# Two-layer trunk with convolution, top-k attention, pooling and gated merges

A Trainium2 kernel in Tile, and a series of changes to it. Each change is traced through the code, then its result is given.

For each of two layers the kernel projects the normalised input with TensorE matmuls whose operands are split into high and low parts, forms pooling, attention and convolution branches, and `merge` gates each branch by a sigmoid built from Tanh before adding it into `acc`. `prep` loads and splits weight units so that `take` finds up to `LOOK = 3` of them prepared, its own included; for blocked pairs of gate columns, `blocks` computes a 2x2 block product from seven multiplications, using the token sums that `build` prepares. All tiles live in pools with fixed slot counts, among them 7 of tag "w", 12 of "b", 4 of "a", 2 of "h" and 4 PSUM tiles of "pj". `Order.read` rebuilds the dependencies from the access patterns, `play` simulates the engines and slots over several passes, and `arrange` chains each engine's instructions in the best order found. Tile adds the semaphores and assigns the slots.

## The inputs

The reference program's inputs, by name, type and shape:

~~~text
x: float32 [1, 512, 1024]
norm_g: float32 [2, 1024]
w_in: float32 [2, 1024, 8776]
conv_w: float32 [2, 3, 512]
w_out_conv: float32 [2, 512, 1024]
q_norm_g: float32 [2, 64]
k_norm_g: float32 [2, 64]
w_out_attn: float32 [2, 512, 1024]
pool_w: float32 [2, 4, 128, 128]
pool_scale: float32 [2, 512]
w_out_pool: float32 [2, 512, 1024]
w_o: float32 [2, 1024, 1024]
~~~

## The kernel

This version passes the check below.

~~~python
import concourse.bass as bass
import concourse.tile as tile
from concourse import mybir
from concourse._compat import with_exitstack
F32 = mybir.dt.float32
F32R = mybir.dt.float32r
AF = mybir.ActivationFunctionType
ALU = mybir.AluOpType
PSUM = bass.MemoryType.PSUM
LAG = 3
QUAD, ATT = 1, 3
FIRST = 2
PASSES = 4
P = 128
S = 512
D = 1024
KT = D // P
DEPTH = 2
NCHUNK = 70 + 3 * 4 + 8
EPS = 1e-6
NEG = -1.0e30
C_COS, C_SIN, C_ID, C_ONE, C_BLK, C_CAU, C_INV, C_EPS, C_END = (
    0, 512, 1024, 1152, 1280, 1408, 1536, 1552, 1553)
V_G, V_CW, V_PS, V_QG, V_KG, V_END = 0, 8, 20, 24, 26, 28
class Order:
    LAT = {"PE": 0.2, "DVE": 0.13, "Activation": 0.14, "Pool": 0.1, "SP": 0.13}
    TO_PE = {"PE": 0.003, "DVE": 0.255, "Activation": 0.27, "Pool": 0.2, "SP": 0.27}
    def lat(self, a, b):
        return self.TO_PE[a] if b == "PE" else self.LAT[a]
    def __init__(self, tc):
        self.tc, self.slot = tc, {}
        self.start = len(tc.nc.cur_bb.bb.instructions)
    def pool(self, pool, name, bufs):
        order = self
        class Pool:
            def tile(self, shape, dtype, *, name, tag=None, bufs=bufs):
                tile = pool.tile(shape, dtype, name=name, **({} if tag is None else dict(tag=tag, bufs=bufs)))
                order.slot[tile.tensor.name if hasattr(tile, "tensor") else tile.name] = (name if tag is None else tag, bufs)
                return tile
        return Pool()
    @staticmethod
    def region(ap):
        t, ap, off = ap.tensor, [list(x) for x in ap.ap], ap.offset
        row = 1
        for n in t.shape[1:]:
            row *= n
        if ap[0][0] != row:
            return t.name, (0, 1 << 30), {0: None}
        p, f = divmod(off, row)
        mask = 1
        for step, n in ap[1:]:
            m = 0
            for i in range(n):
                m |= mask << (i * step)
            mask = m
        return t.name, (p, p + ap[0][1]), mask << f
    def read(self):
        def banks(mask):
            bank = (1 << S) - 1
            return (bank if mask & bank else 0) | (bank << S if mask >> S else 0)
        WHOLE = (1 << 2 * S) - 1
        ops, hist, memo = [], {}, {}
        for inst in self.tc.nc.cur_bb.bb.instructions[self.start:]:
            kind = type(inst).__name__
            if kind == "BassTilePoolBoundary":
                continue
            i = len(ops)
            deps, tiles = set(), []
            acc = []
            for aps, w in ((inst.ins, False), (inst.outs, True)):
                for a in aps:
                    if hasattr(a, "bass_ap"):
                        b = a.bass_ap
                        key = (b.tensor.name, b.offset, tuple(map(tuple, b.ap)))
                        if key not in memo:
                            memo[key] = self.region(b)
                        acc.append((w,) + memo[key])
            acc = [(w, name, ps, banks(mask) if name.split("_")[0] in ("pj", "sc", "pt", "pv") else WHOLE if name.split("_")[0] in ("u",) else mask) for w, name, ps, mask in acc]
            for w, name, (p0, p1), mask in acc:
                tiles.append(name)
                h = hist.setdefault(name, [])
                for j, wj, q0, q1, m in h:
                    one = name[:2] in ("w_", "u_", "uv") and ops[j][0].engine == inst.engine
                    if (w or wj) and (one or p0 < q1 and q0 < p1 and (isinstance(m, dict) or isinstance(mask, dict) or m & mask)):
                        deps.add(j)
            for w, name, (p0, p1), mask in acc:
                h = hist[name]
                if w and not isinstance(mask, dict):
                    h[:] = [x for x in h if not (p0 <= x[2] and x[3] <= p1 and not isinstance(x[4], dict) and (x[4] | mask) == mask)]
                h.append((i, w, p0, p1, mask))
            deps.discard(i)
            ops.append((inst, kind, deps, list(dict.fromkeys(tiles))))
        return ops
    def cost(self, inst, kind):
        def size(a):
            n = 1
            for _, k in a.bass_ap.ap[1:]:
                n *= k
            return n
        aps = [a for a in inst.ins if hasattr(a, "bass_ap")]
        out = inst.outs[0]
        n = size(out)
        psum = any(a.bass_ap.tensor.name.split("_")[0] in ("pj", "sc", "pt", "pv") for a in aps)
        wide = [a for a in aps if size(a) > 1]
        extra = len(aps) > len(wide)
        engine = str(inst.engine).split(".")[-1]
        if kind == "InstMatmult":
            f32 = str(aps[0].dtype).endswith("float32")
            c = (0.0004167 * n + 0.003) * ((4 if n > 128 else 2) if f32 else 1)
            return c, 0.0
        if kind == "InstDMACopy":
            b = n * out.bass_ap.ap[0][1] * 4
            return (0.65 if aps[0].bass_ap.tensor.name in self.slot else 0.48), b / 360e3
        if engine == "Activation":
            return 0.093 - 0.042 * psum + 0.000833 * n + 0.093 * extra, 0.0
        if engine == "Pool":
            return (0.1 if kind == "InstMemset" else 0.1 + 0.0022 * n), 0.0
        if kind in ("InstMax", "InstMatchReplace"):
            return 0.069 + 0.00104 * max(size(a) for a in aps), 0.0
        fast = kind == "InstTensorScalarPtr" and len(wide) == 1 and not psum
        return 0.069 + 0.00104 * n * (0.5 if fast else 1) + 0.061 * extra, 0.0
    def play(self, ops, costs, succ, prio, users):
        import heapq
        n = len(ops)
        engines = sorted({o["e"] for o in ops})
        left = [len(o["deps"]) for o in ops]
        ready = [0.0] * n
        begin, end = [None] * n, [None] * n
        free = dict.fromkeys(engines, 0.0)
        wait = {e: [] for e in engines}
        avail = {e: [] for e in engines}
        live, nexta, uses = {}, {}, {t: len(u) for t, u in users.items()}
        last = dict.fromkeys(users, 0.0)
        has = set()
        dma, table = 0.0, None
        order = {e: [] for e in engines}
        for i in range(n):
            if left[i] == 0:
                heapq.heappush(wait[ops[i]["e"]], (0.0, i))
        events = [0.0]
        releases = []
        done = 0
        t = 0.0
        why = [None] * n
        lastrel = {}
        while done < n:
            if not events:
                break
            t = heapq.heappop(events)
            while events and events[0] <= t + 1e-9:
                heapq.heappop(events)
            while releases and releases[0][0] <= t + 1e-9:
                _, tag, by = heapq.heappop(releases)
                live[tag] -= 1
                lastrel[tag] = by
            again = True
            while again:
                again = False
                for e in engines:
                    while wait[e] and wait[e][0][0] <= t + 1e-9:
                        _, i = heapq.heappop(wait[e])
                        heapq.heappush(avail[e], (prio[i], i))
                    if free[e] > t + 1e-9 or not avail[e]:
                        continue
                    kept, pick = [], None
                    while avail[e]:
                        x = heapq.heappop(avail[e])
                        i = x[1]
                        ok = True
                        need = {}
                        for name, tag, seq, bufs in ops[i]["slots"]:
                            if name in has:
                                continue
                            k = need.get(tag, 0)
                            if nexta.get(tag, 0) + k != seq or live.get(tag, 0) + k >= bufs:
                                ok = False
                                break
                            need[tag] = k + 1
                        if ok:
                            pick = i
                            break
                        kept.append(x)
                    for x in kept:
                        heapq.heappush(avail[e], x)
                    if pick is None:
                        continue
                    i = pick
                    again = True
                    for name, tag, seq, bufs in ops[i]["slots"]:
                        if name in has:
                            continue
                        has.add(name)
                        if live.get(tag, 0) == bufs - 1 and tag in lastrel:
                            why[i] = lastrel[tag]
                        nexta[tag] = nexta.get(tag, 0) + 1
                        live[tag] = live.get(tag, 0) + 1
                    c, x = costs[i]
                    if ops[i]["table"]:
                        if table != ops[i]["table"]:
                            c += 1.3
                            table = ops[i]["table"]
                    begin[i] = t
                    free[e] = t + c
                    if x:
                        a = max(t + c + 0.65, dma)
                        dma = a + x
                        fin = dma + 0.78
                    else:
                        fin = t + c
                    end[i] = fin
                    order[e].append(i)
                    done += 1
                    heapq.heappush(events, free[e])
                    for j in succ[i]:
                        ready[j] = max(ready[j], fin + self.lat(e, ops[j]["e"]))
                        left[j] -= 1
                        if left[j] == 0:
                            heapq.heappush(wait[ops[j]["e"]], (ready[j], j))
                            heapq.heappush(events, max(ready[j], t))
                    for name in ops[i]["tiles"]:
                        if name in uses:
                            uses[name] -= 1
                            last[name] = max(last[name], fin)
                            if uses[name] == 0:
                                heapq.heappush(releases, (last[name] + self.LAT[e], self.slot[name][0], i))
                                heapq.heappush(events, last[name] + self.LAT[e])
        assert done == n, ("stuck", done, n, [(e, [ops[x[1]]["tiles"] for x in avail[e]][:3]) for e in engines])
        return max(end), begin, end, order, why
    def arrange(self, passes=PASSES):
        raw = self.read()
        ops, users, seqs, place = [], {}, {}, {}
        for i, (inst, kind, deps, tiles) in enumerate(raw):
            alloc = []
            for name in tiles:
                if name in self.slot:
                    if name not in users:
                        tag, bufs = self.slot[name]
                        place[name] = tag, seqs.get(tag, 0), bufs
                        seqs[tag] = seqs.get(tag, 0) + 1
                    users.setdefault(name, []).append(i)
                    alloc.append((name,) + place[name])
            table = None
            if kind == "InstActivation":
                f = str(inst.func).split(".")[-1]
                table = {"Exp": "exp", "Tanh": "exp", "Abs_reciprocal_sqrt": "rsqrt"}.get(f)
            ops.append(dict(e=str(inst.engine).split(".")[-1], deps=deps, tiles=tiles, slots=alloc, table=table))
        n = len(ops)
        costs = [self.cost(inst, kind) for inst, kind, _, _ in raw]
        succ = [[] for _ in range(n)]
        for i, o in enumerate(ops):
            for j in o["deps"]:
                succ[j].append(i)
        best = None
        prio = list(range(n))
        for k in range(passes):
            total, begin, end, order, why = self.play(ops, costs, succ, prio, users)
            if best is None or total < best[0]:
                best = (total, order, begin, end)
            need = [0.0] * n
            t = 0.0
            for i in order["PE"]:
                need[i] = t
                t += costs[i][0]
            extra = {}
            for i, w in enumerate(why):
                if w is not None:
                    extra.setdefault(w, []).append(i)
            for i in sorted(range(n), key=lambda i: -begin[i]):
                if ops[i]["e"] == "PE":
                    continue
                e = ops[i]["e"]
                s = [need[j] - self.lat(e, ops[j]["e"]) for j in succ[i] + extra.get(i, [])]
                c, x = costs[i]
                need[i] = (min(s) if s else t) - c - (x + 1.43 if x else 0)
            prio = [float(i) if ops[i]["e"] == "PE" else need[i] for i in range(n)]
        for e, seq in best[1].items():
            for a, b in zip(seq, seq[1:]):
                self.tc.add_manual_dep(raw[b][0], raw[a][0].name,
                                       mybir.DependencyInfo(mybir.DependencyClass.NoSync, mybir.DependencyReason.DATA),
                                       reason="order")
@with_exitstack
def trunk(ctx, tc, xT, wst, vecs, cst, outT):
    nc = tc.nc
    order = Order(tc)
    pool = lambda name, bufs, **kw: order.pool(ctx.enter_context(tc.tile_pool(name=name, bufs=bufs, **kw)), name, bufs)
    xp = pool("xp", 1)
    wp = pool("wp", 3)
    bp = pool("bp", 12)
    wk = pool("wk", 7)
    cp = pool("cp", 1)
    sm = pool("sm", 4)
    pp = pool("pp", 4, space=PSUM)
    dp = pool("dp", 1, space=bass.MemoryType.DRAM)
    dve, act, pe, gp = nc.vector, nc.scalar, nc.tensor, nc.gpsimd
    xp.tile([P, 32], F32, name="gap")
    ct = cp.tile([P, C_END], F32, name="ct")
    vt = cp.tile([P, DEPTH, V_END], F32, name="vt")
    cos, sin = ct[:, C_COS:C_COS + S], ct[:, C_SIN:C_SIN + S]
    ident = ct[:, C_ID:C_ID + P]
    cau = ct[:, C_CAU:C_CAU + P]
    eps = ct[:, C_EPS:C_EPS + 1]
    uid = [0]
    def nm(s):
        uid[0] += 1
        return f"{s}_{uid[0]}"
    def W(dt=F32, n=S):
        return wk.tile([P, n], dt, tag="w", name=nm("w"))
    def A():
        return wk.tile([P, S], F32, tag="a", name=nm("a"), bufs=4)
    def big(dt=F32R):
        return bp.tile([P, 4, S], dt, tag="b", name=nm("b"))
    def pj():
        return pp.tile([P, S], F32, tag="pj", name=nm("pj"), bufs=4)
    def sc():
        return pp.tile([P, S], F32, tag="sc", name=nm("sc"), bufs=2)
    def pt():
        return pp.tile([P, 4, P], F32, tag="pt", name=nm("pt"), bufs=1)
    def pv():
        return pp.tile([P, S], F32, tag="pv", name=nm("pv"), bufs=1)
    def load(dst, src):
        nc.sync.dma_start(dst, src)
    units = []
    for l in range(DEPTH):
        kinds = _kinds()
        for c, kind in enumerate(kinds):
            if kind == "plain":
                units.append((l, c, 0))
            elif kind == "blocks":
                units += [(l, c, 1), (l, c, 2), (l, c, 3)]
    wq = {}
    state = {"next": 0, "used": 0}
    LOOK = 3
    def prep(i):
        l, c, part = units[i]
        hi = wp.tile([P, 1024], F32R, tag="whi", name=nm("whi"), bufs=3)
        lo = wp.tile([P, 1024], F32R, tag="wlo", name=nm("wlo"), bufs=3)
        wq[i] = (hi, lo)
        if part == 0:
            raw = wp.tile([P, 1024], F32, tag="raw", name=nm("raw"), bufs=2)
            n = 1024 // (4 if i == 0 else 2 if i < 3 else 1)
            for j in range(0, 1024, n):
                p = slice(j, j + n)
                load(raw[:, p], wst[l, c, :, p])
                split(hi[:, p], lo[:, p], raw[:, p])
            return
        if part == 1:
            raw = big(F32)
            c0, c1 = (raw[:, 2 * j:2 * j + 2].rearrange("p a b -> p (a b)") for j in range(2))
            load(c0, wst[l, c])
            load(c1, wst[l, c + 1])
            state["raw"] = c0, c1
            split(hi, lo, c0)
            ah, al = (wk.tile([P, S], F32R, tag="a", name=nm("ua"), bufs=4) for _ in range(2))
            split(ah, al, c1[:, S:])
            wq[i] += (ah, al)
            return
        c0, c1 = state["raw"]
        a22, a11, a21, a12 = c0[:, :S], c0[:, S:], c1[:, :S], c1[:, S:]
        u = wk.tile([P, 2, S], F32, tag="h", name=nm("u"), bufs=2)
        if part == 2:
            gp.tensor_tensor(out=u[:, 0], in0=a21, in1=a22, op=ALU.add)
            dve.tensor_tensor(out=u[:, 1], in0=u[:, 0], in1=a11, op=ALU.add)
            state["s2"] = u[:, 1]
        else:
            gp.tensor_tensor(out=u[:, 0], in0=a21, in1=a11, op=ALU.add)
            dve.tensor_tensor(out=u[:, 1], in0=state["s2"], in1=a12, op=ALU.add)
        split(hi, lo, u.rearrange("p a b -> p (a b)"))
    def take():
        i = state["used"]
        state["used"] += 1
        while state["next"] <= min(i + LOOK - 1, len(units) - 1):
            prep(state["next"])
            state["next"] += 1
        return wq.pop(i)
    def evac(out, ps, by):
        dve.tensor_tensor(out=out, in0=ps, in1=by, op=ALU.mult)
    def mm(ps, lhs, rhs, start, stop):
        pe.matmul(ps, lhs, rhs, start=start, stop=stop)
    def transpose(out, src, n=P):
        pe.transpose(out, src, ident if n == P else ident[64:64 + n, 64:64 + n])
    def mm3(ps, lh, ll, rh, rl, start, stop):
        mm(ps, lh, rh, start, False)
        mm(ps, lh, rl, False, False)
        mm(ps, ll, rh, False, stop)
    def split(hi, lo, src, scale=None):
        if scale is None:
            act.activation(hi, src, AF.Copy)
            dve.tensor_tensor(out=lo, in0=src, in1=hi.bitcast(F32), op=ALU.subtract)
        else:
            act.activation(hi, src, AF.Copy, scale=scale)
            dve.scalar_tensor_tensor(lo, src, scale, hi.bitcast(F32), op0=ALU.mult, op1=ALU.subtract)
    def mm2(ps, lhs, src):
        hi, lo = W(F32R), W(F32R)
        split(hi, lo, src)
        mm(ps, lhs, hi, True, False)
        mm(ps, lhs, lo, False, True)
    xh = {}
    def load_x(l, k, xt):
        if k % 4 == 0:
            xh["b"] = big(), big()
        xh[k] = tuple(b[:, k % 4] for b in xh["b"])
        split(*xh[k], xt, vt[:, l, V_G + k:V_G + k + 1])
        sq = A()
        act.activation(sq, xt, AF.Square)
        if k == 0:
            xh["ss"] = xp.tile([P, S], F32, name=nm("ss"), tag="ss")
            gp.tensor_copy(xh["ss"], sq)
        else:
            gp.tensor_tensor(out=xh["ss"], in0=xh["ss"], in1=sq, op=ALU.add)
    def rsqrt(dst, ps, inv_n):
        s, y, h = W(), W(), W()
        dve.tensor_scalar(h, ps, -0.5 * inv_n, -0.5 * EPS, op0=ALU.mult, op1=ALU.add)
        act.activation(y, ps, AF.Abs_reciprocal_sqrt, bias=eps, scale=inv_n)
        dve.tensor_tensor(out=s, in0=y, in1=y, op=ALU.mult)
        dve.tensor_tensor(out=h, in0=h, in1=s, op=ALU.mult)
        dve.scalar_tensor_tensor(dst, h, 1.5, y, op0=ALU.add, op1=ALU.mult)
    xs = dp.tile([KT, P, S], F32, name="xs")
    load(vt, vecs)
    for k in range(KT):
        if k in (0, 2, 4):
            prep(state["next"])
            state["next"] += 1
        if k % 4 == 0:
            xin = big(F32)
        load(xin[:, k % 4], xT[k])
        load_x(0, k, xin[:, k % 4])
    load(ct, cst)
    ob = cp.tile([P, 2, P], F32R, name="ob")
    act.activation(ob.rearrange("p a b -> p (a b)"), ct[:, C_ONE:C_ONE + 2 * P], AF.Copy)
    ones_r, blk_r = ob[:, 0], ob[:, 1]
    def project(src=lambda k: xh[k]):
        hi, lo = take()
        ps = pj()
        for k in range(KT):
            c = slice(k * P, (k + 1) * P)
            mm3(ps, hi[:, c], lo[:, c], *src(k), k == 0, k == KT - 1)
        return ps
    def wavefront(n, src, head):
        ws = [take() for _ in range(n)]
        pss = [pj() for _ in range(n)]
        ks = [range(KT - 1), [KT - 1]]
        order = [(u, k) for k in range(KT) for u in range(n)] if head else [(u, k) for part in ks for u in range(n) for k in part]
        for u, k in order:
            c = slice(k * P, (k + 1) * P)
            mm3(pss[u], ws[u][0][:, c], ws[u][1][:, c], *src(k), k == 0, k == KT - 1)
        return pss
    for l in range(DEPTH):
        ps_ik, pa0, pb0 = wavefront(3, lambda k: xh[k], l == 0)
        raw_ik = W()
        act.activation(raw_ik[:72], ps_ik[:72], AF.Copy)
        def rope(A, B, c, s, gA=None, gB=None):
            t = [W() for _ in range(4)]
            for i, (u, m, g) in enumerate(((A, c, gA), (B, s, gB), (B, c, gB), (A, s, gA))):
                if g is None:
                    dve.tensor_tensor(out=t[i], in0=u, in1=m, op=ALU.mult)
                else:
                    dve.scalar_tensor_tensor(t[i], u, g, m, op0=ALU.mult, op1=ALU.mult)
            dve.tensor_tensor(out=t[0], in0=t[0], in1=t[1], op=ALU.subtract)
            dve.tensor_tensor(out=t[2], in0=t[2], in1=t[3], op=ALU.add)
            return t[0], t[2]
        def halves(A, B, n=P):
            r = []
            for u in (A, B):
                h = wk.tile([P, 2, S], F32R, tag="h", name=nm("h"), bufs=2)
                split(h[:n, 0], h[:n, 1], u[:n])
                r.append(h)
            return r
        def move(pairs):
            for d, u in pairs:
                load(d.bitcast(F32), u.bitcast(F32))
        def stack(A, B):
            st = big()
            hs = halves(A, B)
            move([(st[32 * r:32 * r + 32, j], hs[r % 2][32 * j:32 * j + 32, r // 2]) for j in range(4) for r in range(4)])
            return st
        iq = [stack(*rope(pa0, pb0, cos, sin))]
        rb = xh["ss"]
        ps_r = sc()
        mm2(ps_r, ones_r, rb)
        rsqrt(rb, ps_r, 1.0 / D)
        rc, rs = W(), W()
        dve.tensor_tensor(out=rc, in0=rb, in1=cos, op=ALU.mult)
        dve.tensor_tensor(out=rs, in0=rb, in1=sin, op=ALU.mult)
        pa = project()
        tk = [W() for _ in range(4)]
        for i, (r0, m) in enumerate(((0, rc), (32, rs), (32, rc), (0, rs))):
            dve.tensor_tensor(out=tk[i][:32], in0=raw_ik[r0:r0 + 32], in1=m[r0:r0 + 32], op=ALU.mult)
        iwt = W()
        dve.tensor_tensor(out=iwt[64:72], in0=raw_ik[64:72], in1=rb[64:72], op=ALU.mult)
        dve.tensor_tensor(out=iwt[64:72], in0=iwt[64:72], in1=rb[64:72], op=ALU.mult)
        dve.tensor_tensor(out=tk[0][:32], in0=tk[0][:32], in1=tk[1][:32], op=ALU.subtract)
        dve.tensor_tensor(out=tk[2][:32], in0=tk[2][:32], in1=tk[3][:32], op=ALU.add)
        ik = big()
        a, b = halves(tk[0], tk[2], 32)
        move([(ik[32 * r:32 * r + 32, 0:2], (a, b)[r % 2][:32]) for r in range(4)])
        pb = project()
        iq.append(stack(*rope(pa, pb, cos, sin)))
        iw = cp.tile([P, 4, 8], F32, name=nm("iw"), tag="iw")
        rcol = cp.tile([P, 4], F32, name=nm("rcol"), tag="rcol")
        def columns():
            pw = pt()
            for t in range(1, 4):
                transpose(pw[:, t, :8], iwt[64:72, t * P:(t + 1) * P], 8)
            act.activation(iw[:, 1:], pw[:, 1:, :8], AF.Copy, scale=float(64 ** -0.5 * 8 ** -0.5))
            ptr = pt()
            for t in range(4):
                transpose(ptr[:, t, :], rb[:, t * P:(t + 1) * P])
            dve.tensor_copy(rcol, ptr[:, :, 0])
        columns()
        bias = [cau] + [cp.tile([P, (b + 1) * P], F32, name=nm("score"), tag=f"score{b}") for b in range(1, 4)]
        def select():
            for b in range(1, 4):
                w = (b + 1) * P
                score = bias[b]
                for h in range(8):
                    ps = sc()
                    lhs = iq[h // 4][:, h % 4, b * P:(b + 1) * P]
                    mm(ps[:, :w], lhs, ik[:, 0, :w], True, False)
                    mm(ps[:, :w], lhs, ik[:, 1, :w], False, True)
                    rl = A()
                    act.activation(rl[:, :w], ps[:, :w], AF.Relu)
                    if h == 0:
                        dve.tensor_scalar(score, rl[:, :w], iw[:, b, h:h + 1], 0.0, op0=ALU.mult, op1=ALU.add)
                    else:
                        dve.scalar_tensor_tensor(score, rl[:, :w], iw[:, b, h:h + 1], score, op0=ALU.mult, op1=ALU.add)
                dve.scalar_tensor_tensor(score[:, b * P:], cau, 2.0e8, score[:, b * P:], op0=ALU.mult, op1=ALU.add)
            for b in range(1, 4):
                score = bias[b]
                for _ in range(16):
                    m8 = sm.tile([P, 8], F32, name=nm("m8"), tag="m8")
                    dve.max(m8, score)
                    dve.match_replace(score, m8, score, -3.0e38)
                dve.tensor_scalar(score, score, -2.5e38, NEG, op0=ALU.is_gt, op1=ALU.mult)
        def silu2(ps, out=None):
            g = W()
            evac(g, ps, rb)
            th = W()
            act.activation(th, g, AF.Tanh, scale=0.5)
            if out is None:
                out = th
            dve.scalar_tensor_tensor(out, th, 1.0, g, op0=ALU.add, op1=ALU.mult)
            return out
        def build():
            rows = bp.tile([P, 4, 1024], F32R, tag="k", name=nm("th"), bufs=1)
            tail = [wk.tile([P, 13 * P], F32R, name=nm("tl"), tag="ptr", bufs=2) for _ in range(2)]
            ends = [cp.tile([P, (b + 1) * P], F32R, name=nm("te"), tag=f"score{b}") for b in range(1, 4)]
            q = 256
            los = [t[:, j * q:j * q + q] for t in tail for j in range(6)]
            los += [ends[0], ends[1][:, :q], ends[2][:, :q], ends[2][:, q:]]
            runs = {(0, 0): tail[0][:, :S], (0, 1): tail[0][:, S:2 * S], (1, 0): tail[0][:, 2 * S:3 * S], (1, 1): tail[1][:, :S],
                    (2, 0): tail[1][:, S:2 * S], (2, 1): tail[1][:, 2 * S:3 * S], (3, 1): ends[2]}
            full = {(0, 0): tail[0][:, :2 * S], (2, 0): tail[1][:, S:3 * S]}
            b1, b2h, b2l = big(), big(), big()
            t = bt
            t["22"] = True
            for k in range(4):
                x = []
                for j in range(2):
                    xj = A() if j else wk.tile([P, S + 16], F32, tag="z", name=nm("z"), bufs=3)[:, :S]
                    load(xj, xT[k + 4 * j] if l == 0 else xs[k + 4 * j])
                    g = vt[:, l, V_G + k + 4 * j:V_G + k + 4 * j + 1]
                    dve.scalar_tensor_tensor(xj, xj, g, rb, op0=ALU.mult, op1=ALU.mult)
                    x += [xj[:, :q], xj[:, q:]]
                x11, x12, x21, x22 = x
                t["11", k] = b1[:, k, :q], b1[:, k, q:]
                split(*t["11", k], x11)
                t["21", k] = b2h[:, k, :q], b2l[:, k, :q]
                split(*t["21", k], x21)
                t["22", k] = b2h[:, k, q:], b2l[:, k, q:]
                split(*t["22", k], x22)
                uv = wk.tile([P, 2, S], F32, tag="h", name=nm("uv"), bufs=2)
                u, v = uv[:, 0], uv[:, 1]
                gp.tensor_tensor(out=u[:, :q], in0=x11, in1=x12, op=ALU.subtract)
                gp.tensor_tensor(out=v[:, :q], in0=u[:, :q], in1=x22, op=ALU.add)
                gp.tensor_tensor(out=u[:, q:], in0=x22, in1=x12, op=ALU.subtract)
                gp.tensor_tensor(out=v[:, q:], in0=v[:, :q], in1=x21, op=ALU.subtract)
                for j, (n, w) in enumerate((("1", u), ("3", u), ("2", v), ("4", v))):
                    t[n, k] = rows[:, k, j * q:j * q + q], los[4 * k + j]
                if (k, 0) in full:
                    split(rows[:, k], full[k, 0], uv.rearrange("p a b -> p (a b)"))
                    continue
                for j, w in enumerate((u, v)):
                    hi = rows[:, k, j * S:j * S + S]
                    if (k, j) in runs:
                        split(hi, runs[k, j], w)
                    else:
                        for e in range(2):
                            split(hi[:, e * q:e * q + q], los[4 * k + 2 * j + e], w[:, e * q:e * q + q])
        bt = {}
        def product(out, part, at, t, name):
            hi, lo = part
            for k in range(4):
                c = slice(at + k * P, at + (k + 1) * P)
                mm3(out, hi[:, c], lo[:, c], *t[name, k], k == 0, k == 3)
        def blocks(t, a, b):
            w1, w2, w3 = take(), take(), take()
            w1, w4 = w1[:2], w1[2:]
            q = 256
            h0, h1 = slice(0, q), slice(q, 2 * q)
            p0, p1, p2, p3 = pj(), pj(), pj(), pj()
            s, u = W(), W()
            pair = lambda x: x.rearrange("p (a b) -> p a b", a=2)
            add = lambda out, x, y, op=ALU.add: dve.tensor_tensor(out=out, in0=x, in1=y, op=op)
            product(p0[:, h0], w1, S, t, "11")
            act.activation(s[:, h0], p0[:, h0], AF.Copy)
            product(p2[:, h1], w1, 0, t, "4")
            product(p3[:, h1], w2, S, t, "2")
            add(s[:, h1], s[:, h0], p3[:, h1], ALU.subtract)
            product(p1[:, h0], w2, 0, t, "1")
            product(p1[:, h1], w3, 0, t, "3")
            add(pair(u), pair(p1), s[:, h1].unsqueeze(1).to_broadcast([P, 2, q]))
            add(b[:, h1], p1[:, h0], u[:, h1])
            add(b[:, h0], p2[:, h1], u[:, h1])
            product(p2[:, h0], w3, S, t, "22")
            add(a[:, h1], p2[:, h0], u[:, h0])
            product(p3[:, h0], w4, 0, t, "21")
            add(a[:, h0], p3[:, h0], s[:, h0])
        def merge(yh, yl, acc, first, last, plain=4):
            for d2 in range(0, KT, 2):
                gs = []
                t = d2 >= 2 * plain
                if t:
                    gs = [W(), W()]
                    blocks(bt, *gs[::-1])
                    for g, sign in zip(gs, (-1, 1)):
                        act.activation(g, g, AF.Tanh, scale=0.5 * sign)
                for _ in range(0 if t else 2):
                    ps = project()
                    g = W()
                    evac(g, ps, rb)
                    act.activation(g, g, AF.Tanh, scale=0.5)
                    gs.append(g)
                hi, lo = take()
                for e, g in enumerate(gs):
                    d = d2 + e
                    py = sc() if t else pj()
                    for k in range(4):
                        c = slice(e * S + k * P, e * S + (k + 1) * P)
                        mm3(py, hi[:, c], lo[:, c], yh[:, k, :], yl[:, k, :], k == 0, k == 3)
                    a = acc[d // 4][:, d % 4, :]
                    dve.scalar_tensor_tensor(a if first else g, g, 1.0, py, op0=ALU.add, op1=ALU.mult)
                    if not first:
                        gp.tensor_tensor(out=a, in0=a, in1=g, op=ALU.add)
                    if last is not None:
                        split(last[0][d // 4][:, d % 4, :], last[1][d // 4][:, d % 4, :], a, 0.5)
        pwh, pwl = take()
        yh, yl = big(), big()
        for i in range(4):
            win = 2 << i
            ps = project()
            if i == 1:
                select()
            u = wk.tile([P, S + 16], F32, name=nm("z"), tag="z", bufs=3)
            gp.memset(u[:, :16], 0.0)
            evac(u[:, 16:], ps, rb)
            a = u
            n = 1
            while n < win:
                b = wk.tile([P, S + 16], F32, name=nm("zz"), tag="z", bufs=3)
                lo = 2 * n - 1
                dve.tensor_tensor(out=b[:, lo:], in0=a[:, lo:], in1=a[:, lo - n:S + 16 - n], op=ALU.add)
                a = b
                n *= 2
            m = W()
            dve.scalar_tensor_tensor(m, a[:, 16:], 1.0 / win, u[:, 16:], op0=ALU.mult, op1=ALU.subtract)
            e = win - 1
            dve.tensor_tensor(out=m[:, :e], in0=a[:, 16:16 + e], in1=ct[:, C_INV:C_INV + e], op=ALU.mult)
            dve.tensor_tensor(out=m[:, :e], in0=m[:, :e], in1=u[:, 16:16 + e], op=ALU.subtract)
            mh = wk.tile([P, 2, S], F32R, tag="h", name=nm("h"), bufs=2)
            mh, ml = mh[:, 0], mh[:, 1]
            split(mh, ml, m)
            th = silu2(project())
            def mix(i=i, mh=mh, ml=ml, th=th, yh=yh, yl=yl):
                pm = sc()
                c = slice(i * P, (i + 1) * P)
                mm(pm, pwh[:, c], mh, True, False)
                mm(pm, pwh[:, c], ml, False, False)
                mm(pm, pwl[:, c], mh, False, True)
                dve.scalar_tensor_tensor(th, pm, vt[:, l, V_PS + i:V_PS + i + 1], th, op0=ALU.mult, op1=ALU.mult)
                split(yh[:, i, :], yl[:, i, :], th, 0.5)
            mix()
        acc = [big(F32), big(F32)]
        merge(yh, yl, acc, True, None)
        def normed(gcol, then):
            A, B = W(), W()
            for u in (A, B):
                ps = project()
                evac(u, ps, rb)
            s0, s1 = W(), W()
            act.activation(s0, A, AF.Square)
            act.activation(s1, B, AF.Square)
            gp.tensor_tensor(out=s0, in0=s0, in1=s1, op=ALU.add)
            def rest():
                ps = sc()
                mm2(ps, blk_r, s0)
                y = W()
                rsqrt(y, ps, 1.0 / 64)
                c, s = W(), W()
                dve.tensor_tensor(out=c, in0=y, in1=cos, op=ALU.mult)
                dve.tensor_tensor(out=s, in0=y, in1=sin, op=ALU.mult)
                then(*rope(A, B, c, s, gA=vt[:, l, gcol:gcol + 1], gB=vt[:, l, gcol + 1:gcol + 2]))
            rest()
        def qk_quad():
            quad = []
            def keys(A, B):
                st = bp.tile([P, 2, 4, S], F32R, tag="k", name=nm("k"), bufs=1)
                hs = halves(A, B)
                move([(st[32 * r:32 * r + 32, :, j], hs[r % 2][32 * j:32 * j + 32]) for j in range(4) for r in range(4)])
                quad.extend([st[:, 0], st[:, 1]])
            normed(V_QG, lambda A, B: quad.append(stack(A, B)))
            normed(V_KG, keys)
            return quad
        quad = qk_quad()
        vps = [pj(), pj(), pj(), pv()]
        for c in range(4):
            hi, lo = take()
            for k2 in range(2):
                k = 2 * c + k2
                w = slice(k2 * S, (k2 + 1) * S)
                for t in range(4):
                    ts = slice(t * P, (t + 1) * P)
                    mm3(vps[t], xh[k][0][:, ts], xh[k][1][:, ts], hi[:, w], lo[:, w], k == 0, k == KT - 1)
        vv = [big(), big()]
        vv = [vv[t // 2][:, 2 * (t % 2):2 * (t % 2) + 2, :].rearrange("p a (b c d) -> p (a b) c d", c=2, d=64) for t in range(4)]
        for t in range(4):
            r = rcol[:, t:t + 1]
            src = vps[t].rearrange("p (b d) -> p b d", d=64)
            act.activation(vv[t][:, :, 0, :], src, AF.Copy, scale=r)
            dve.scalar_tensor_tensor(vv[t][:, :, 1, :], src, r, vv[t][:, :, 0, :].bitcast(F32), op0=ALU.mult, op1=ALU.subtract)
        def attention(qd, q, khh, kll):
            pts, prs = {}, {}
            def scores(j, b):
                w = (b + 1) * P
                ps = sc()
                lhs = q[:, j, b * P:(b + 1) * P]
                mm(ps[:, :w], lhs, khh[:, j, :w], True, False)
                mm(ps[:, :w], lhs, kll[:, j, :w], False, True)
                pr = prs[j, b] = A()
                mn = sm.tile([P, 1], F32, name=nm("mn"), tag="mn")
                dve.tensor_tensor_reduce(out=pr[:, :w], in0=ps[:, :w], in1=bias[b], scale=-0.125, scalar=3.0e38,
                                         op0=ALU.add, op1=ALU.min, accum_out=mn)
                zs = sm.tile([P, 1], F32, name=nm("zs"), tag="zs")
                act.activation(pr[:, :w], pr[:, :w], AF.Exp, bias=mn, scale=-1.0, accum_out=zs)
                rz = sm.tile([P, 1], F32, name=nm("rz"), tag="rz")
                dve.reciprocal(rz, zs)
                act.activation(pr[:, :w], pr[:, :w], AF.Copy, scale=rz)
            def turn(j, b):
                if b == 0:
                    pts[j] = [wk.tile([P, 13, P], F32R, name=nm("pth"), tag="ptr", bufs=2) for _ in range(2)]
                pr = prs.pop((j, b))
                pst = pt()
                for c in range(b + 1):
                    transpose(pst[:, c, :], pr[:, c * P:(c + 1) * P])
                dh, dl = (t[:, b:b + 3 * b + 1:3, :] for t in pts[j])
                act.activation(dh, pst[:, :b + 1, :], AF.Copy)
                dve.tensor_tensor(out=dl, in0=pst[:, :b + 1, :], in1=dh.bitcast(F32), op=ALU.subtract)
            def values(j):
                h = 4 * qd + j
                pth, ptl = pts.pop(j)
                po = pv()
                for c in range(4):
                    o = po[:, c * P:]
                    rows = slice(4 * c, 3 * c + 4)
                    vs = vv[c][:, h].rearrange("p a b -> p (a b)")
                    mm(o, vs, pth[:, rows, :].rearrange("p a b -> p (a b)"), c == 0, False)
                    mm(o, vs, ptl[:, rows, :].rearrange("p a b -> p (a b)"), False, c == 3)
                r0 = 64 * (h % 2)
                t = A()
                act.activation(t[r0:r0 + 64], po[64 - r0:128 - r0], AF.Copy)
                dve.tensor_tensor(out=t[r0:r0 + 64], in0=po[r0:r0 + 64], in1=t[r0:r0 + 64], op=ALU.add)
                y = yb[r0:r0 + 64, h // 2, :]
                dve.tensor_tensor(out=y, in0=t[r0:r0 + 64], in1=y, op=ALU.mult)
            blocks = [(j, b) for j in range(4) for b in range(4)]
            for n in range(16 + LAG + 1):
                if n < 16:
                    scores(*blocks[n])
                if n > LAG and blocks[n - LAG - 1][1] == 3:
                    values(blocks[n - LAG - 1][0])
                if LAG <= n < 16 + LAG:
                    turn(*blocks[n - LAG])
        yb = big(F32)
        for i in range(4):
            if i == 2:
                attention(0, *quad)
            ps = project()
            silu2(ps, yb[:, i, :])
        yh, yl = big(), big()
        for i in range(4):
            if i == QUAD:
                quad = qk_quad()
            if i == ATT:
                attention(1, *quad)
            cw = lambda j: vt[:, l, V_CW + 4 * j + i:V_CW + 4 * j + i + 1]
            ps = project()
            z = wk.tile([P, S + 16], F32, name=nm("z"), tag="z", bufs=3)
            gp.memset(z[:, 14:16], 0.0)
            evac(z[:, 16:], ps, rb)
            ps = project()
            t = W()
            evac(t, ps, rb)
            dve.tensor_tensor(out=z[:, 16:], in0=z[:, 16:], in1=t, op=ALU.mult)
            y = W()
            dve.tensor_scalar_mul(y, z[:, 14:14 + S], cw(0))
            dve.scalar_tensor_tensor(y, z[:, 15:15 + S], cw(1), y, op0=ALU.mult, op1=ALU.add)
            dve.scalar_tensor_tensor(y, z[:, 16:16 + S], cw(2), y, op0=ALU.mult, op1=ALU.add)
            ps = project()
            t = W()
            evac(t, ps, rb)
            dve.tensor_tensor(out=y, in0=y, in1=t, op=ALU.mult)
            th = silu2(project())
            dve.tensor_tensor(out=y, in0=y, in1=th, op=ALU.mult)
            split(yh[:, i, :], yl[:, i, :], y, 0.5)
        build()
        merge(yh, yl, acc, False, None, FIRST)
        yh, yl = big(), big()
        for i in range(4):
            split(yh[:, i, :], yl[:, i, :], yb[:, i, :], 0.5)
        mh = [big(), big()]
        ml = [big(), big()]
        merge(yh, yl, acc, False, (mh, ml), 0)
        src = lambda k: (mh[k // 4][:, k % 4, :], ml[k // 4][:, k % 4, :])
        def residual(d, ps):
            xt = W()
            load(xt, xT[d] if l == 0 else xs[d])
            dve.tensor_tensor(out=xt, in0=ps, in1=xt, op=ALU.add)
            if l + 1 < DEPTH:
                load(xs[d], xt)
                load_x(l + 1, d, xt)
            else:
                load(outT[d], xt)
        for d, ps in enumerate(wavefront(2, src, False)):
            residual(d, ps)
        for d in range(2, KT):
            residual(d, project(src))
    order.arrange()
def _columns():
    import numpy as np
    sizes = (512,) * 9 + (64, 8, 512, 512, 3072)
    off = np.concatenate([[0], np.cumsum(sizes)])
    cb, cc, cx, cg, q, k, v, ag, iq, ik, iw, pu, pg, mg = off[:14]
    r = np.arange
    def ab(base, qd):
        heads = [4 * qd + j for j in range(4)]
        a = np.concatenate([base + 64 * h + r(32) for h in heads])
        return [a, a + 32]
    t = [np.concatenate([ik + r(64), iw + r(8)])]
    t += ab(iq, 0) + ab(iq, 1)
    t += ["pw"]
    for i in range(4):
        t += [b + P * i + r(P) for b in (pu, pg)]
    t += ["gC"]
    t += ab(q, 0) + ab(k, 0)
    t += ["v"] * 4
    t += [ag + P * i + r(P) for i in range(4)]
    for i in range(4):
        if i == QUAD:
            t += ab(q, 1) + ab(k, 1)
        t += [b + P * i + r(P) for b in (cc, cx, cb, cg)]
    t += ["gA", "gB"]
    return t, v, mg
def _kinds():
    kinds = []
    for t in _columns()[0]:
        if isinstance(t, str) and t[0] == "g":
            for d in range(4):
                kinds += (["blocks", "second"] if _blocked(t, d) else ["plain"] * 2) + ["plain"]
        else:
            kinds.append("plain")
    return kinds + ["plain"] * KT
def _blocked(gate, d):
    return gate == "gB" or gate == "gA" and d >= FIRST
def _layout(x, norm_g, w_in, conv_w, w_out_conv, q_norm_g, k_norm_g, w_out_attn, pool_w, pool_scale, w_out_pool, w_o):
    import numpy as np
    tiles, v0, mg0 = _columns()
    wst = np.zeros((DEPTH, NCHUNK, P, 1024), np.float32)
    def pair(dst, w, a, b):
        h = KT // 2
        for j, x in enumerate((w[:, h:, b], w[:, :h, a], w[:, :h, b], w[:, h:, a])):
            dst[j // 2, :, (j % 2) * S:(j % 2 + 1) * S] = x.reshape(P, S)
    outs = {"gA": (0, w_out_conv), "gB": (1, w_out_attn), "gC": (2, w_out_pool)}
    for l in range(DEPTH):
        w = w_in[l].reshape(KT, P, -1).transpose(1, 0, 2)
        n = 0
        vc = 0
        for t in tiles:
            if isinstance(t, str) and t == "v":
                wst[l, n] = w[:, 2 * vc:2 * vc + 2, v0:v0 + S].reshape(P, 1024)
                vc += 1
                n += 1
            elif isinstance(t, str) and t == "pw":
                wst[l, n, :, :S] = pool_w[l].transpose(1, 0, 2).reshape(P, S)
                n += 1
            elif isinstance(t, str):
                br, wo = outs[t]
                wo = wo[l].reshape(4, P, KT, P).transpose(1, 2, 0, 3)
                for d in range(0, KT, 2):
                    cols = [mg0 + br * D + (d + e) * P + np.arange(P) for e in range(2)]
                    if not _blocked(t, d // 2):
                        for e in range(2):
                            wst[l, n + e] = w[:, :, cols[e]].reshape(P, 1024)
                    else:
                        pair(wst[l, n:n + 2], w, *cols[::-1])
                    wst[l, n + 2] = wo[:, d:d + 2].reshape(P, 1024)
                    n += 3
            else:
                wst[l, n].reshape(P, KT, P)[:, :, :len(t)] = w[:, :, t]
                n += 1
        wo = w_o[l].reshape(KT, P, KT, P).transpose(1, 2, 0, 3)
        for d in range(KT):
            wst[l, n] = wo[:, d].reshape(P, 1024)
            n += 1
        assert n == NCHUNK
    vecs = np.zeros((P, DEPTH, V_END), np.float32)
    vecs[:, :, V_G:V_G + 8] = norm_g.reshape(DEPTH, KT, P).transpose(2, 0, 1)
    vecs[:, :, V_CW:V_CW + 12] = conv_w.reshape(DEPTH, 12, P).transpose(2, 0, 1)
    vecs[:, :, V_PS:V_PS + 4] = pool_scale.reshape(DEPTH, 4, P).transpose(2, 0, 1)
    f = np.arange(P) % 32
    for col, g in ((V_QG, q_norm_g), (V_KG, k_norm_g)):
        vecs[:, :, col] = g[:, f].T
        vecs[:, :, col + 1] = g[:, f + 32].T
    xT = np.ascontiguousarray(x[0].T.reshape(KT, P, S))
    return xT, wst, vecs
def _constants():
    import numpy as np
    c = np.zeros((P, C_END), np.float32)
    inv = (np.float32(1.0) / (np.float32(10000.0) ** (np.arange(0, 64, 2, dtype=np.float32) / np.float32(64)))).astype(np.float32)
    ang = (np.arange(S, dtype=np.float32)[:, None] * inv[None, :]).astype(np.float32)
    f = np.arange(P) % 32
    c[:, C_COS:C_COS + S] = np.cos(ang).astype(np.float32).T[f]
    c[:, C_SIN:C_SIN + S] = np.sin(ang).astype(np.float32).T[f]
    c[:, C_ID:C_ID + P] = np.eye(P)
    c[:, C_ONE:C_ONE + P] = 1.0
    i = np.arange(P)
    c[:, C_BLK:C_BLK + P] = (i[:, None] // 32) == (i[None, :] // 32)
    c[:, C_CAU:C_CAU + P] = np.where(i[None, :] > i[:, None], NEG, 0.0)
    c[:, C_INV:C_INV + 16] = 1.0 / np.arange(1, 17)
    c[:, C_EPS] = EPS
    return c
def kernel(**inputs):
    import numpy as np
    import concourse.bacc as bacc
    from concourse.bass_utils import run_bass_kernel_spmd
    xT, wst, vecs = _layout(**{k: np.asarray(v) for k, v in inputs.items()})
    arrays = {"in_x": xT, "in_w": wst, "in_v": vecs, "in_c": _constants()}
    nc = bacc.Bacc("TRN2", target_bir_lowering=False, num_devices=1)
    args = [nc.dram_tensor(n, a.shape, mybir.dt.from_np(a.dtype), kind="ExternalInput").ap() for n, a in arrays.items()]
    args.append(nc.dram_tensor("out_x", (KT, P, S), F32, kind="ExternalOutput").ap())
    with tile.TileContext(nc) as tc:
        trunk(tc, *args)
    r = run_bass_kernel_spmd(nc, [arrays], core_ids=[0])
    got = r.results[0]["out_x"]
    return np.ascontiguousarray(got.reshape(D, S).T)[None]
~~~

## The check

Each version is built for the chip and then run in the instruction-level simulator with its race detector on. The run must end, and the outputs must be finite and agree with the reference within bounds. A version can fail by a data race (a PSUM bank conflict among them), a semaphore race, a deadlock, NaN or inf, wrong values, a read of memory that it has not written, or a refusal by the build. The simulator fills memory that was never written with NaN and refuses most reads of bytes that still belong to an earlier tile. Tile gives a tile its slot at its first write; tiles of one tag take their slots in the order in which the code first writes them, while other ready work may be reordered; a deadlock over slots is found when the kernel is built.

## Change 1, to the kernel above

~~~diff
--- before.py
+++ after.py
@@ -568,17 +568,13 @@
                 split(*t["21", k], x21)
                 t["22", k] = b2h[:, k, q:], b2l[:, k, q:]
                 split(*t["22", k], x22)
-                uv = wk.tile([P, 2, S], F32, tag="h", name=nm("uv"), bufs=2)
-                u, v = uv[:, 0], uv[:, 1]
+                u, v = W(), W()
                 gp.tensor_tensor(out=u[:, :q], in0=x11, in1=x12, op=ALU.subtract)
                 gp.tensor_tensor(out=v[:, :q], in0=u[:, :q], in1=x22, op=ALU.add)
                 gp.tensor_tensor(out=u[:, q:], in0=x22, in1=x12, op=ALU.subtract)
                 gp.tensor_tensor(out=v[:, q:], in0=v[:, :q], in1=x21, op=ALU.subtract)
                 for j, (n, w) in enumerate((("1", u), ("3", u), ("2", v), ("4", v))):
                     t[n, k] = rows[:, k, j * q:j * q + q], los[4 * k + j]
-                if (k, 0) in full:
-                    split(rows[:, k], full[k, 0], uv.rearrange("p a b -> p (a b)"))
-                    continue
                 for j, w in enumerate((u, v)):
                     hi = rows[:, k, j * S:j * S + S]
                     if (k, j) in runs:
~~~

In `build`, the shared `uv` tile of tag "h" is replaced by two `W()` tiles, `u` and `v`, and the combined split through `full` is dropped in favour of the per-half splits. Two things are to be checked: whether tag "w" has slots for `u` and `v` wherever `build` first writes them, and whether `runs` and `los` cover every region that `t[n, k]` names.

Tag "w" has 7 slots, from `wk = pool("wk", 7)`. Each of the four trips first writes `u` with `out=u[:, :q]` on Pool, then `v` with the next line, which reads `u[:, :q]`. Their last readers are the same trip's `split` calls, whose outputs lie in `rows`, `tail` and `ends`, none of tag "w". The convolution loop's `y`, `t` and `th` have all their readers before `build`. Two tiles a trip meet 7 slots. Their names start with `w_`, so `one` keeps `u[:, :q]` ahead of `u[:, q:]` on Pool, and the slot is taken by the code's first write.

`los` has 6 + 6 pieces of 256 columns from `tail` and 4 from `ends`, 16 in all; `t[n, k]` names `los[4 * k + j]`. `runs` covers pieces 0 to 11 in pairs, and `(3, 1)`, which is `ends[2]`, is pieces 14 and 15. Only `(3, 0)` is absent, and the `for e in range(2)` loop writes pieces 12 and 13. `rows[:, k, j * S:j * S + S]` for j = 0, 1 fills all 1024 columns, so every named region is written.

Verdict: it passes the check.

Result: the version passed the check.

## Change 2, to the kernel above

~~~diff
--- before.py
+++ after.py
@@ -58,7 +58,6 @@
         def banks(mask):
             bank = (1 << S) - 1
             return (bank if mask & bank else 0) | (bank << S if mask >> S else 0)
-        WHOLE = (1 << 2 * S) - 1
         ops, hist, memo = [], {}, {}
         for inst in self.tc.nc.cur_bb.bb.instructions[self.start:]:
             kind = type(inst).__name__
@@ -75,7 +74,7 @@
                         if key not in memo:
                             memo[key] = self.region(b)
                         acc.append((w,) + memo[key])
-            acc = [(w, name, ps, banks(mask) if name.split("_")[0] in ("pj", "sc", "pt", "pv") else WHOLE if name.split("_")[0] in ("u",) else mask) for w, name, ps, mask in acc]
+            acc = [(w, name, ps, banks(mask) if name.split("_")[0] in ("pj", "sc", "pt", "pv") else mask) for w, name, ps, mask in acc]
             for w, name, (p0, p1), mask in acc:
                 tiles.append(name)
                 h = hist.setdefault(name, [])
~~~

The dependency reader of `Order` no longer treats an access to a `u` tile of `prep` as touching the whole tile, and uses the exact mask instead. Two things are to be checked: whether the order `play` gives the writes of `u[:, 0]` and `u[:, 1]` is one Tile's slot assignment can follow, and whether `state["s2"]` stays held until its last read.

`WHOLE` applied to `u_` tiles, which only `prep` makes. In part 2 `u[:, 1]` reads `u[:, 0]`, so that edge stays. Part 3 loses one edge: Pool writes `u[:, 0]` from `a21` and `a11`, the Vector engine writes `u[:, 1]` from `state["s2"]` and `a12`. In the code Pool's write comes first, so the tile's place in tag "h" goes with it. Its inputs `c0` and `c1` were already read by part 2's adds when `s2` exists, so it never waits for later data.

A circle would need other Pool work to hold `u[:, 0]` back until a write of the next "h" tile comes ahead of it. That work is `merge`'s add into `acc`, 0.1 + 0.0022 * 512 = 1.23 µs in `cost`, each fed by its own `py` of 12 matmuls, 2.6 µs. When `play` starts `u[:, 1]`, `u[:, 0]` is ready as well; the Vector engine then spends 0.6 µs on it and 0.6 µs on the input of a later add, and `LAT` adds 0.13, so Pool ends the add under way and takes `u[:, 0]` before that later add is ready.

`state["s2"]` is a view of part 2's tile. Part 3's add names that tile as an input, so its release counts that read. Tag "h" has 2 slots, one per part, and no other "h" tile is first written between the two parts.

Verdict: it passes the check.

Result: the version passed the check.

## Change 3, to the kernel above

~~~diff
--- before.py
+++ after.py
@@ -9,8 +9,8 @@
 PSUM = bass.MemoryType.PSUM
 LAG = 3
 QUAD, ATT = 1, 3
-FIRST = 2
-PASSES = 4
+FIRST = 3
+PASSES = 6
 P = 128
 S = 512
 D = 1024
@@ -24,7 +24,7 @@
 V_G, V_CW, V_PS, V_QG, V_KG, V_END = 0, 8, 20, 24, 26, 28
 class Order:
     LAT = {"PE": 0.2, "DVE": 0.13, "Activation": 0.14, "Pool": 0.1, "SP": 0.13}
-    TO_PE = {"PE": 0.003, "DVE": 0.255, "Activation": 0.27, "Pool": 0.2, "SP": 0.27}
+    TO_PE = {"PE": 0.0, "DVE": 0.255, "Activation": 0.27, "Pool": 0.2, "SP": 0.27}
     def lat(self, a, b):
         return self.TO_PE[a] if b == "PE" else self.LAT[a]
     def __init__(self, tc):
@@ -106,7 +106,7 @@
         engine = str(inst.engine).split(".")[-1]
         if kind == "InstMatmult":
             f32 = str(aps[0].dtype).endswith("float32")
-            c = (0.0004167 * n + 0.003) * ((4 if n > 128 else 2) if f32 else 1)
+            c = (0.000423 * n + 0.01) * ((4 if n > 128 else 2) if f32 else 1)
             return c, 0.0
         if kind == "InstDMACopy":
             b = n * out.bass_ap.ap[0][1] * 4
@@ -114,9 +114,10 @@
         if engine == "Activation":
             return 0.093 - 0.042 * psum + 0.000833 * n + 0.093 * extra, 0.0
         if engine == "Pool":
-            return (0.1 if kind == "InstMemset" else 0.1 + 0.0022 * n), 0.0
+            return (0.1 if kind == "InstMemset" else 0.1 + 0.003 * n), 0.0
         if kind in ("InstMax", "InstMatchReplace"):
-            return 0.069 + 0.00104 * max(size(a) for a in aps), 0.0
+            n = max(size(a) for a in aps)
+            return 0.069 + 0.00104 * n + 0.076 * (kind == "InstMatchReplace"), 0.0
         fast = kind == "InstTensorScalarPtr" and len(wide) == 1 and not psum
         return 0.069 + 0.00104 * n * (0.5 if fast else 1) + 0.061 * extra, 0.0
     def play(self, ops, costs, succ, prio, users):
@@ -358,11 +359,11 @@
         a22, a11, a21, a12 = c0[:, :S], c0[:, S:], c1[:, :S], c1[:, S:]
         u = wk.tile([P, 2, S], F32, tag="h", name=nm("u"), bufs=2)
         if part == 2:
-            gp.tensor_tensor(out=u[:, 0], in0=a21, in1=a22, op=ALU.add)
+            dve.tensor_tensor(out=u[:, 0], in0=a21, in1=a22, op=ALU.add)
             dve.tensor_tensor(out=u[:, 1], in0=u[:, 0], in1=a11, op=ALU.add)
             state["s2"] = u[:, 1]
         else:
-            gp.tensor_tensor(out=u[:, 0], in0=a21, in1=a11, op=ALU.add)
+            dve.tensor_tensor(out=u[:, 0], in0=a21, in1=a11, op=ALU.add)
             dve.tensor_tensor(out=u[:, 1], in0=state["s2"], in1=a12, op=ALU.add)
         split(hi, lo, u.rearrange("p a b -> p (a b)"))
     def take():
@@ -570,10 +571,10 @@
                 split(*t["22", k], x22)
                 uv = wk.tile([P, 2, S], F32, tag="h", name=nm("uv"), bufs=2)
                 u, v = uv[:, 0], uv[:, 1]
-                gp.tensor_tensor(out=u[:, :q], in0=x11, in1=x12, op=ALU.subtract)
-                gp.tensor_tensor(out=v[:, :q], in0=u[:, :q], in1=x22, op=ALU.add)
-                gp.tensor_tensor(out=u[:, q:], in0=x22, in1=x12, op=ALU.subtract)
-                gp.tensor_tensor(out=v[:, q:], in0=v[:, :q], in1=x21, op=ALU.subtract)
+                dve.tensor_tensor(out=u[:, :q], in0=x11, in1=x12, op=ALU.subtract)
+                dve.tensor_tensor(out=v[:, :q], in0=u[:, :q], in1=x22, op=ALU.add)
+                dve.tensor_tensor(out=u[:, q:], in0=x22, in1=x12, op=ALU.subtract)
+                dve.tensor_tensor(out=v[:, q:], in0=v[:, :q], in1=x21, op=ALU.subtract)
                 for j, (n, w) in enumerate((("1", u), ("3", u), ("2", v), ("4", v))):
                     t[n, k] = rows[:, k, j * q:j * q + q], los[4 * k + j]
                 if (k, 0) in full:
~~~

The change raises `FIRST` and `PASSES`, adjusts costs in the scheduling model, and moves the additions and subtractions of `prep` and `build` from Pool to the Vector engine. Two things are to be checked: whether the engine orders `arrange` now fixes can be met by Tile's slots without deadlock, and whether `merge`, `_kinds` and `_layout` agree on which pairs are blocked.

All the adds of `prep` and the four subtract and add lines of `build` now run on the Vector engine. Their tiles are named `u_` and `uv_`, so `one` orders `u[:, 0]` before `u[:, 1]` and `u[:, :q]` before `u[:, q:]`; the `w_` outputs of `blocks` are ordered likewise. On each such tile the code's first write stays first, and it takes the slot. `play` starts an instruction on a tile not yet in `has` only when `nexta` equals the tile's `seq` and `live` is below `bufs`, so on these tiles, where the code's first write stays first, the recorded orders already respect the slots. New costs and six passes only choose among such orders. `build` fills tag "b" exactly: 4 `xh`, 2 `acc`, `yb`, `yh`, `yl`, 3 of its own. The first blocked `raw` follows when the plain gates release `xh`.

`merge` has `t = d2 >= 2 * plain`, true for `gA` at d2 = 6 only. `_blocked` asks `d >= FIRST`; `_kinds` passes 0 to 3 and `_layout` passes `d // 2`, so both choose pair 3. A plain pair has 3 units and 3 takes, a blocked one 4 and 4. Both occupy 3 chunks, so `NCHUNK` stands.

Verdict: it passes the check.

Result: the version passed the check.

## Change 4, on top of change 1

~~~diff
--- before.py
+++ after.py
@@ -80,7 +80,7 @@
                 tiles.append(name)
                 h = hist.setdefault(name, [])
                 for j, wj, q0, q1, m in h:
-                    one = name[:2] in ("w_", "u_", "uv") and ops[j][0].engine == inst.engine
+                    one = name[:2] in ("w_", "u_") and ops[j][0].engine == inst.engine
                     if (w or wj) and (one or p0 < q1 and q0 < p1 and (isinstance(m, dict) or isinstance(mask, dict) or m & mask)):
                         deps.add(j)
             for w, name, (p0, p1), mask in acc:
@@ -549,7 +549,6 @@
             los += [ends[0], ends[1][:, :q], ends[2][:, :q], ends[2][:, q:]]
             runs = {(0, 0): tail[0][:, :S], (0, 1): tail[0][:, S:2 * S], (1, 0): tail[0][:, 2 * S:3 * S], (1, 1): tail[1][:, :S],
                     (2, 0): tail[1][:, S:2 * S], (2, 1): tail[1][:, 2 * S:3 * S], (3, 1): ends[2]}
-            full = {(0, 0): tail[0][:, :2 * S], (2, 0): tail[1][:, S:3 * S]}
             b1, b2h, b2l = big(), big(), big()
             t = bt
             t["22"] = True
@@ -614,6 +613,8 @@
         def merge(yh, yl, acc, first, last, plain=4):
             for d2 in range(0, KT, 2):
                 gs = []
+                if d2 == 2 * plain and "22" not in bt:
+                    build()
                 t = d2 >= 2 * plain
                 if t:
                     gs = [W(), W()]
@@ -806,7 +807,6 @@
             th = silu2(project())
             dve.tensor_tensor(out=y, in0=y, in1=th, op=ALU.mult)
             split(yh[:, i, :], yl[:, i, :], y, 0.5)
-        build()
         merge(yh, yl, acc, False, None, FIRST)
         yh, yl = big(), big()
         for i in range(4):
@@ -895,7 +895,7 @@
                         for e in range(2):
                             wst[l, n + e] = w[:, :, cols[e]].reshape(P, 1024)
                     else:
-                        pair(wst[l, n:n + 2], w, *cols[::-1])
+                        pair(wst[l, n:n + 2], w, *cols)
                     wst[l, n + 2] = wo[:, d:d + 2].reshape(P, 1024)
                     n += 3
             else:
~~~

The call to `build` moves into `merge` before the first blocked pair, `_layout` packs each pair in plain column order, and the leftover `uv` and `full` entries go. Two things are to be checked: whether the outputs of `blocks`, their Tanh signs and the columns given to `pair` match, and whether tiles `prep` takes ahead leave `build` its slots.

`pair(wst[l, n:n + 2], w, *cols)` binds `a` to `cols[0]` and `b` to `cols[1]`; `prep` reads `a11`, `a12` from the first and `a21`, `a22` from the second. In `blocks`, `add(a[:, h0], p3[:, h0], s[:, h0])` is a12·x21 + a11·x11, the gate of `cols[0]`; the `b` adds give minus the gate of `cols[1]`. The call is still `blocks(bt, *gs[::-1])`, so `gs[0]` is `b` and `gs[1]` is `a`. The signs `(-1, 1)` fit. The columns do not: `gs[0]` carries the gate of tile d + 1, yet `for e, g in enumerate(gs):` multiplies it into the `py` of tile d, since `wo[:, d:d + 2]` keeps its order.

`build` runs at d2 = 4 with parts 1 and 2 prepared. Tag "b" holds 4 `xh`, 2 `acc`, `yb`, `yh`, `yl` and `raw`, 10; `b1` and `b2h` make 12, and `b2l` follows once the earlier plain matmuls release `xh`. Tag "a" holds 2 and cycles the other 2; "w" needs 2 of 7. The kernel ends with the two gates of every blocked pair exchanged.

Verdict: it gives wrong values.

Result: the version gave wrong values.

~~~text
output 0 (1, 512, 1024): relative error 3.409e-01 (under 2e-2 is asked for); farthest at (0, 393, 966): 2.4537391662597656 for 0.13506507873535156
~~~

## Change 5, on top of change 3

~~~diff
--- before.py
+++ after.py
@@ -80,8 +80,7 @@
                 tiles.append(name)
                 h = hist.setdefault(name, [])
                 for j, wj, q0, q1, m in h:
-                    one = name[:2] in ("w_", "u_", "uv") and ops[j][0].engine == inst.engine
-                    if (w or wj) and (one or p0 < q1 and q0 < p1 and (isinstance(m, dict) or isinstance(mask, dict) or m & mask)):
+                    if (w or wj) and p0 < q1 and q0 < p1 and (isinstance(m, dict) or isinstance(mask, dict) or m & mask):
                         deps.add(j)
             for w, name, (p0, p1), mask in acc:
                 h = hist[name]
@@ -106,7 +105,7 @@
         engine = str(inst.engine).split(".")[-1]
         if kind == "InstMatmult":
             f32 = str(aps[0].dtype).endswith("float32")
-            c = (0.000423 * n + 0.01) * ((4 if n > 128 else 2) if f32 else 1)
+            c = (0.0004167 * n + 0.003) * ((4 if n > 128 else 2) if f32 else 1)
             return c, 0.0
         if kind == "InstDMACopy":
             b = n * out.bass_ap.ap[0][1] * 4
@@ -114,10 +113,9 @@
         if engine == "Activation":
             return 0.093 - 0.042 * psum + 0.000833 * n + 0.093 * extra, 0.0
         if engine == "Pool":
-            return (0.1 if kind == "InstMemset" else 0.1 + 0.003 * n), 0.0
+            return (0.1 if kind == "InstMemset" else 0.1 + 0.0022 * n), 0.0
         if kind in ("InstMax", "InstMatchReplace"):
-            n = max(size(a) for a in aps)
-            return 0.069 + 0.00104 * n + 0.076 * (kind == "InstMatchReplace"), 0.0
+            return 0.069 + 0.00104 * max(size(a) for a in aps), 0.0
         fast = kind == "InstTensorScalarPtr" and len(wide) == 1 and not psum
         return 0.069 + 0.00104 * n * (0.5 if fast else 1) + 0.061 * extra, 0.0
     def play(self, ops, costs, succ, prio, users):
~~~

The dependency reader drops its rule ordering same-engine accesses to the `w`, `u` and `uv` tiles, and several cost formulas return to earlier values. Two things are to be checked: whether the write `play` puts first on each such tile is also the code's first write, and whether the engine orders with the new costs can be met without deadlock.

In `blocks` the tile `b` is `gs[0]`, tag "w". The code writes it first by `add(b[:, h1], p1[:, h0], u[:, h1])`, then by `add(b[:, h0], p2[:, h1], u[:, h1])`, both on the Vector engine and both ready when `add(pair(u), ...)` ends. Their masks are disjoint, and without `one` no edge joins them. `banks` makes `product(p2[:, h0], w3, S, t, "22")` wait for the second add, while the first feeds only a Tanh. From the second pass on, `need` therefore ranks `b[:, h0]` ahead of `b[:, h1]`.

The circle: `arrange` chains `b[:, h0]` before `b[:, h1]`, and likely an add into `a` before `b[:, h1]` too, since `play` counts `b`'s slot at `b[:, h0]`; but `b`'s turn in tag "w" goes with `b[:, h1]`, the code's first write. `a`, next in the tag, cannot pass `b[:, h1]`. So `p1` stays held for `b[:, h1]`, and `p2` and `p3` for the adds into `a`: 3 of 4 "pj" slots. `p0` was freed by its Activation copy and serves the next call's `p0`; that call's `p2` finds none. Later weight splits stand behind on the Vector engine, so both "raw" slots stay held and the next load waits. The circle does not rest on the new costs.

Verdict: it deadlocks.

Result: the version deadlocked.

~~~text
DeadlockException: Deadlock detected!
Tile raw_931_4451 (needed by I-4452, InstDMACopy from kernel.py::320) is waiting for a slot of tag 'raw' of pool 'wp' (bufs=2); all of that tag's slots are held by raw_883_4119, raw_907_4285.
Tile pj_891_4136 (needed by I-4153, InstMatmult from kernel.py::377) is waiting for a slot of tag 'pj' of pool 'pp' (bufs=4); all of that tag's slots are held by pj_860_3959, pj_861_3960, pj_862_3961, pj_889_4134.
If the tiles on a line above must be live at the same time, raise bufs= for their tag or give some of them another tag.
  line 947, in kernel: with tile.TileContext(nc) as tc:
~~~

## Change 6, on top of change 1

~~~diff
--- before.py
+++ after.py
@@ -80,7 +80,7 @@
                 tiles.append(name)
                 h = hist.setdefault(name, [])
                 for j, wj, q0, q1, m in h:
-                    one = name[:2] in ("w_", "u_", "uv") and ops[j][0].engine == inst.engine
+                    one = ops[j][0].engine == inst.engine
                     if (w or wj) and (one or p0 < q1 and q0 < p1 and (isinstance(m, dict) or isinstance(mask, dict) or m & mask)):
                         deps.add(j)
             for w, name, (p0, p1), mask in acc:
@@ -549,7 +549,6 @@
             los += [ends[0], ends[1][:, :q], ends[2][:, :q], ends[2][:, q:]]
             runs = {(0, 0): tail[0][:, :S], (0, 1): tail[0][:, S:2 * S], (1, 0): tail[0][:, 2 * S:3 * S], (1, 1): tail[1][:, :S],
                     (2, 0): tail[1][:, S:2 * S], (2, 1): tail[1][:, 2 * S:3 * S], (3, 1): ends[2]}
-            full = {(0, 0): tail[0][:, :2 * S], (2, 0): tail[1][:, S:3 * S]}
             b1, b2h, b2l = big(), big(), big()
             t = bt
             t["22"] = True
@@ -614,11 +613,13 @@
         def merge(yh, yl, acc, first, last, plain=4):
             for d2 in range(0, KT, 2):
                 gs = []
+                if d2 == 2 * plain and "22" not in bt:
+                    build()
                 t = d2 >= 2 * plain
                 if t:
                     gs = [W(), W()]
-                    blocks(bt, *gs[::-1])
-                    for g, sign in zip(gs, (-1, 1)):
+                    blocks(bt, *gs)
+                    for g, sign in zip(gs, (1, -1)):
                         act.activation(g, g, AF.Tanh, scale=0.5 * sign)
                 for _ in range(0 if t else 2):
                     ps = project()
@@ -806,7 +807,6 @@
             th = silu2(project())
             dve.tensor_tensor(out=y, in0=y, in1=th, op=ALU.mult)
             split(yh[:, i, :], yl[:, i, :], y, 0.5)
-        build()
         merge(yh, yl, acc, False, None, FIRST)
         yh, yl = big(), big()
         for i in range(4):
@@ -895,7 +895,7 @@
                         for e in range(2):
                             wst[l, n + e] = w[:, :, cols[e]].reshape(P, 1024)
                     else:
-                        pair(wst[l, n:n + 2], w, *cols[::-1])
+                        pair(wst[l, n:n + 2], w, *cols)
                     wst[l, n + 2] = wo[:, d:d + 2].reshape(P, 1024)
                     n += 3
             else:
~~~

The dependency reader orders all same-engine accesses to one tile that involve a write, `build` moves into `merge`, and `blocks` and `pair` switch to plain column order. Two things are to be checked: whether `play` completes with the added edges and yields orders Tile's slots can follow, and whether `gs`, the Tanh signs and the columns of `pair` agree.

`one` now adds an edge for any earlier access `j` of the same tile on the same engine when either writes. `hist` holds only earlier instructions, so every edge runs forward in code and `play` always has an instruction with `left` = 0. The code's first write to a tile precedes all other accesses on its engine: `load(c0, wst[l, c])` before `load(c1, wst[l, c + 1])`, `b[:, h1]` before `b[:, h0]`. Among accesses from one engine, the slot `play` books is thus the one Tile gives at that write; accesses from different engines are ordered as before. `build` at d2 = 4 finds "b" holding 4 `xh`, 2 `acc`, `yb`, `yh`, `yl`, `raw`: 10 of 12. Its third tile takes an `xh` slot, freed by plain matmuls placed earlier. "a" has 2 of 4 left for one `A()` a trip; "w" needs 2 of 7.

`pair(..., *cols)` gives `a` the columns of tile d and `b` those of d + 1. `blocks(bt, *gs)` makes `gs[0]` the output `a`, a11·x11 + a12·x21 with sign 1, and `gs[1]` the output `b`, the negated gate, with sign -1. `enumerate(gs)` pairs them with tiles d and d + 1, so all three agree.

Verdict: it passes the check.

Result: the version passed the check.
